# A change to a kernel

A Trainium2 kernel in raw Bass. Each change is traced through the code before it is run; then its result is given, and at the end why.

## The inputs

From the reference program:

~~~python
D_MODEL = 1024
BATCH = 1
SEQ = 256
DEPTH = 2
DEC_BATCH = 8
DEC_SEQ = 4
PAST_LEN = 2048
PAGE_SIZE = 128
A_WIDTH = D_MODEL
A_GROUPS = 8
A_GROUP_DIM = A_WIDTH // A_GROUPS
A_CHUNK = 128
R_HEADS = 4
R_QK_DIM = D_MODEL // R_HEADS
R_V_DIM = 2 * R_QK_DIM
R_QK_WIDTH = R_HEADS * R_QK_DIM
R_V_WIDTH = R_HEADS * R_V_DIM
R_CHUNK = 128
ROPE_BASE = 10000.0
IN_COLS = 2 * A_WIDTH + 2 * R_QK_WIDTH + 2 * R_V_WIDTH + 2 * D_MODEL
N_GROUPS = 4
EXPERTS_PER_GROUP = 8
N_EXPERTS = N_GROUPS * EXPERTS_PER_GROUP
TOP_K = 2
EXPERT_DIM = 256
EPS = 1e-6
kernel_name = "hybrid_gmlp_retention_hmoe_decode_step"
_drawn_inputs = setup_inputs
def setup_inputs(seed: int = 0) -> dict:
    key = jax.random.key(seed)
    ks = jax.random.split(key, 24)
    nrm = jax.random.normal
    D = D_MODEL
    f32 = jnp.float32
    return {
        "x_prompt": nrm(ks[0], (BATCH, SEQ, D), f32),
        "x_sample": nrm(ks[1], (DEC_BATCH, DEC_SEQ, D), f32),
        "state_ret": 0.05 * nrm(ks[2], (DEPTH, DEC_BATCH, R_HEADS, R_QK_DIM, R_V_DIM), f32),
        "c_prompt": nrm(ks[3], (BATCH, D), f32),
        "c_sample": nrm(ks[4], (DEC_BATCH, D), f32),
        "w_mod": 0.5 * D ** -0.5 * nrm(ks[5], (DEPTH, D, 6 * D), f32),
        "b_mod": 0.02 * nrm(ks[6], (DEPTH, 6 * D), f32),
        "norm1_g": 1.0 + 0.02 * nrm(ks[7], (DEPTH, D), f32),
        "w_in": D ** -0.5 * nrm(ks[8], (DEPTH, D, IN_COLS), f32),
        "ln_v_g": 1.0 + 0.02 * nrm(ks[9], (DEPTH, A_WIDTH), f32),
        "ln_v_b": 0.02 * nrm(ks[10], (DEPTH, A_WIDTH), f32),
        "w_s": A_CHUNK ** -0.5 * nrm(ks[11], (DEPTH, A_GROUPS, A_CHUNK, A_CHUNK), f32),
        "b_s": 1.0 + 0.02 * nrm(ks[12], (DEPTH, A_GROUPS, A_CHUNK), f32),
        "w_a_out": A_WIDTH ** -0.5 * nrm(ks[13], (DEPTH, A_WIDTH, D), f32),
        "w_b_out": R_V_WIDTH ** -0.5 * nrm(ks[14], (DEPTH, R_V_WIDTH, D), f32),
        "w_o": D ** -0.5 * nrm(ks[15], (DEPTH, D, D), f32),
        "norm2_g": 1.0 + 0.02 * nrm(ks[16], (DEPTH, D), f32),
        "w_router_group": D ** -0.5 * nrm(ks[17], (DEPTH, D, N_GROUPS), f32),
        "b_router_group": 0.01 * nrm(ks[18], (DEPTH, N_GROUPS), f32),
        "w_router_expert": D ** -0.5 * nrm(ks[19], (DEPTH, D, N_EXPERTS), f32),
        "b_router_expert": 0.01 * nrm(ks[20], (DEPTH, N_EXPERTS), f32),
        "w_gate": D ** -0.5 * nrm(ks[21], (DEPTH, N_EXPERTS, D, EXPERT_DIM), f32),
        "w_up": D ** -0.5 * nrm(ks[22], (DEPTH, N_EXPERTS, D, EXPERT_DIM), f32),
        "w_down": EXPERT_DIM ** -0.5 * nrm(ks[23], (DEPTH, N_EXPERTS, EXPERT_DIM, D), f32),
        "final_g": 1.0 + 0.02 * nrm(jax.random.fold_in(key, 99), (D,), f32),
    }
def setup_inputs(seed=0):
    import zlib
    import numpy as np
    out = dict(_drawn_inputs(seed))
    spreads = {}
    factors = {'ln_v_g': 2.761,
     'ln_v_b': 2.86,
     'b_s': 7.474,
     'norm2_g': 3.329,
     'b_router_group': 8.0,
     'b_router_expert': 6.963,
     'final_g': 2.856}
    for name, (base, spread) in spreads.items():
        noise = np.random.default_rng([zlib.crc32(name.encode()), seed]).standard_normal(out[name].shape)
        drawn = base * np.exp(spread * noise) if base else spread * noise
        out[name] = __import__('jax').numpy.asarray(drawn.astype(out[name].dtype))
    for name, factor in factors.items():
        out[name] = (out[name] * factor).astype(out[name].dtype)
    return out
~~~

## The kernel

This version passes the check below. Parts that the changes do not touch are left out, as marked.

~~~python
import math
from contextlib import ExitStack
import numpy as np
import concourse.bass as bass
from concourse import mybir
D = 1024
SEQ = 256
DEPTH = 2
NB, NT = 8, 4
NS = NB * NT
TOK = SEQ + NS
PAST = 2048
P = 128
KT = D // P
HEADS, DK, DV = 4, 256, 512
QKW, VW = HEADS * DK, HEADS * DV
GROUPS, PER_GROUP, FE = 4, 8, 256
NE = GROUPS * PER_GROUP
ROWS = 1 + NB
EPS = 1e-6
SLOT = 4096
RING = 4
CAP = 64
OCAP = 128
PACK = 2 * TOK
HGW = PACK + OCAP
SORTED = -(-PACK // P)
PAIRS = NE // 2
NOVER = (2 * TOK) // (CAP + 1)
MODS = 12
SLOT_STEPS = (
    [("mod", i) for i in range(MODS)] + [(kind, i) for kind in ("v", "u", "ga", "a", "q", "k") for i in range(2)]
    + [("vr", i) for i in range(4)] + [("gr", i) for i in range(4)] + [("st", i) for i in range(NB)]
    + [("gb", 0), ("gb", 1)] + [("b", i) for i in range(4)] + [("o", 0), ("o", 1)]
)
SLOT_OF = {s: n for n, s in enumerate(SLOT_STEPS)}
TOKEN_SLOTS = len(SLOT_STEPS)
MOE_SLOTS = NE // 2 * 3
LAYER_SLOTS = TOKEN_SLOTS + MOE_SLOTS
AHEAD = 6
LATE_FINAL = [(1, 2, 3), (1, 2, 3)]
def layer_steps(l):
    early = (
        [("mod", (0, 0)), ("mod", (0, 2)), ("fold", "first"), ("scale", "low"), ("affine", "low")]
        + [("va", "p0"), ("mod", (0, 1)), ("va", "p1"), ("mod", (0, 3)), ("va", "s"), ("fold", "start"), ("scale", "high"), ("affine", "high")]
    ) if l == 0 else [("affine", 1)]
    begin = [("rstd", 1)] + early
    gmlp = (
        [("v", 0), ("v", 1), ("u", 0), ("lnfold", 0), ("u", 1), ("lnfold", 1), ("mix", 0), ("mix", 1), ("ga", 0)]
# ... lines 50 to 56 stand in the diff
        spread += [step] + late[n:n + 1]
        if n == min(len(late), len(columns) - 1):
            spread += [("fold", "token"), ("scale", 2)]
    retention = (
        [("kts", 0), ("scs", 0), ("kt", 0), ("sc", 0)]
        + [("gr", 0), ("st", 0), ("gr", 1), ("st", 1), ("gr", 2), ("st", 2), ("gr", 3), ("st", 3)]
        + [("r1", 0), ("gb", 0), ("st", 4), ("y", 0), ("f", 0), ("fout", 0), ("kt", 1), ("sc", 1), ("st", 5), ("r1", 1), ("y", 1)]
        + [("kt", 2), ("sc", 2), ("st", 6), ("r1", 2), ("y", 2), ("kt", 3), ("sc", 3), ("st", 7), ("r1", 3), ("y", 3)] + ([] if 3 in LATE_FINAL[l] else [("f", 3), ("fout", 3)])
        + [("ysum", 0), ("gb", 1), ("bts", 0)] + [("bt", i) for i in range(8)]
        + [("gc", 1)] + [("b", i) for i in range(4)]
    )
    ahead = [("mod", (1, i)) for i in range(4)] if l == 0 else [("mod", (1, 10)), ("mod", (1, 11))]
# ... lines 69 to 75 stand in the diff
    return begin + gmlp + spread + retention + route
STEPS = [layer_steps(l) for l in range(DEPTH)]
LAST_MODS = [[("mod", (1, i)) for i in range(4, AHEAD)], []]
GROUPS_OF_MODS = {
# ... lines 80 to 88 stand in the diff
YBANK = 7
RIDE = P + NS
SEVEN_KINDS = ("u", "ga", "a", "q", "k", "vr", "gr")
SEVEN_TILES = ["m1", "m3", "c11", "m5", "m6", "m7", "m4"]
def seven(step):
    kind, i = step
    return kind in SEVEN_KINDS or kind == "b" or step == ("v", 1)
SEVEN_AT = {s: n for n, s in enumerate((l, s) for l in range(DEPTH) for s in STEPS[l] if seven(s))}
BENT_AT = {s: n for n, s in enumerate((l, s) for l in range(DEPTH) for s in STEPS[l] if seven(s) and s[0] in ("v", "u", "ga", "gr"))}
def tiles_of(step, l):
    kind, i = step
    if seven(step):
        return (["s"] if kind in ("v", "vr", "gr") else []) + SEVEN_TILES
    if kind in ("v", "vr", "gr"):
        return ["p0", "p1", "s"]
    if step == ("gb", 1):
        return ["c0", "c1"]
    if kind == "gc":
        return ["c2", "c3"]
    if kind in ("gb", "o"):
        return ["c0", "c1", "c2", "c3"]
    if kind == "mod":
        return ["modp"]
    if kind == "st":
        return [f"{dt}{h}" for dt in range(2) for h in range(HEADS)]
    if kind == "r1":
        return ["y0"]
    if kind == "y":
        return ["y1"]
    if kind == "f":
        return ["f0", "f1"]
    if kind == "htok":
        return ["lgt"] + [f"h{j}" for j in range(6)]
    if kind == "place":
        return ["pos", "cnt"]
    if kind == "gather":
        return [f"s{t}{half}" for t in range(SORTED) for half in range(2)]
    if kind in ("va", "ysum", "offsets", "ssq", "scale", "affine", "fold", "rstd", "busy", "fout"):
        return []
    if kind == "logits":
        return ["lg"]
    if kind == "ob":
        return ["ob"]
    return ["t"]
TILES, used = {}, [0] * 8
def use(key, b):
    TILES[key] = (b, used[b])
    used[b] += 1
turn, waiting = 0, None
def use_fold(b=None):
    global turn, waiting
    if waiting is not None:
        use((*waiting, "modt"), turn % 7 if b is None else b)
        turn += b is None
    waiting = None
for _l in range(DEPTH):
    if _l == 0:
        use((0, "ss1"), YBANK)
    for _s in STEPS[_l]:
        if _s[0] == "ssq":
            use((_l, "ss2"), YBANK)
        if _s == ("st", 0):
            use((_l, "ysample"), YBANK)
        for _t in tiles_of(_s, _l):
            if _t == "c11":
                use((_l, _s, _t), TILES[_l, _s, "m1"][0])
                continue
            use((_l, _s, _t), turn % 7)
            turn += 1
        if _s[0] == "mod" or _s[0] == "fold" and waiting is not None and FOLD_OF[waiting[1][1]][0:2] == (_l, _s[1]):
            use_fold(YBANK if _s in (("fold", "next"), ("fold", "gate")) else None)
        if _s[0] == "mod":
            waiting = (_l, _s)
    for _p in range(PAIRS):
        late = [("bc0", 2), ("bc1", 1), ("bc2", 3)] if _p == 0 else []
        for _t, _b in [("gu", _p % 2)] + late + [("t", 2), ("y0", 3), ("y1", 4)]:
            use((_l, ("pair", _p), _t), _b)
        if _p == PAIRS - 1:
            for _n, _s in enumerate(LAST_MODS[_l]):
                use((_l, _s, "modp"), _n)
# ... lines 169 to 174 left out
for _l in range(DEPTH):
    for _s in STEPS[_l]:
        kind, i = _s
        if kind == "mod":
# ... lines 179 to 183 left out
        elif _s in SLOT_OF and (_l, _s) not in LOADS:
# ... lines 185 to 198 left out
MOD_TURN = {m: n for n, m in enumerate(key[1][1] for key in LOADS if key[1][0] == "mod")}
# ... lines 200 to 205 left out
def row_of(key):
    l, step = key
    if step[0] == "mod":
        m, i = step[1]
        return m * LAYER_SLOTS + SLOT_OF["mod", i]
# ... lines 211 to 215 left out
for _name, _width in [
# ... lines 217 to 219 left out
    ("zeta", HEADS), ("zeta0", HEADS), ("zetas", NB), ("iota", PACK), ("iota4", 4), ("iota8", 8), ("iota32", NE),
# ... lines 221 to 239 left out
def constants():
# ... lines 241 to 274 left out
    put("iota", np.broadcast_to(np.arange(PACK), (P, PACK)))
# ... lines 276 to 301 left out
def build(nc, stream, consts, params, x_in, c_in, gfin, y_out, state_out, state_sample_out, v_out):
    f32, i32 = mybir.dt.float32, mybir.dt.int32
    ALU, ACT, AX = mybir.AluOpType, mybir.ActivationFunctionType, mybir.AxisListType
    with ExitStack() as ctx:
# ... lines 306 to 339 left out
        sorted_rows = [nc.dram_tensor(f"sorted_rows{l}", (PACK, D), f32).ap() for l in range(DEPTH)]
# ... lines 341 to 396 left out
        place = [0]
        def X(*shape):
            at = place[0]
            place[0] += int(np.prod(shape))
# ... lines 401 to 404 left out
        place[0] = KT * P + SLOT
        square = {1: W(place[0], KT, TOK), 2: W(SG_AT, KT, TOK)}
        hg = X(KT, HGW)
        ot1, ot2 = W(place[0], NOVER, NE), W(place[0] + NOVER * NE, NOVER, NE)
        pick12, above = W(place[0] + 2 * TOK, 2, 3, NE), W(place[0] + 2 * TOK + NOVER * NE, 3, NE)
# ... lines 410 to 418 left out
        xs.append(W(place[0], KT, P))
# ... lines 420 to 426 left out
        assert place[0] <= WORK
# ... lines 428 to 502 left out
        def wait_made(eng, key):
            b, u = TILES[key]
            eng.wait_ge(acc_ready[b], u + 1)
            return ps[b]
# ... lines 507 to 545 left out
        def _(sp):
# ... lines 547 to 563 left out
            for n in range(RING, len(LOADS)):
# ... lines 565 to 571 left out
                if LOADS[n][1] == ("pair", 0, 2):
                    layer = LOADS[n][0]
                    sp.wait_ge(sorted_stored, (layer + 1) * 16 * 6)
                    for t in range(SORTED):
                        rows = min(P, PACK - t * P)
# ... lines 577 to 596 left out
        def _(pool):
# ... lines 598 to 608 left out
            for l in range(DEPTH):
# ... lines 610 to 620 left out
                for step in STEPS[l]:
# ... lines 622 to 654 left out
                    elif kind == "place":
# ... lines 656 to 668 left out
                with pool.If(number > 0):
                    pool.wait_ge(sorted_stored, (l + 1) * 16 * 6)
                    wait_made(pool, (l, ("gather", 0), f"s{SORTED - 1}1"))
# ... lines 672 to 686 left out
        def _(pe):
# ... lines 688 to 817 left out
            for l in range(DEPTH):
                for step in STEPS[l]:
                    kind, i = step
                    if kind == "mod":
                        if l == 0 and step == ("mod", (0, 0)):
# ... lines 823 to 988 left out
                    elif kind == "busy":
# ... lines 990 to 992 left out
                    elif kind == "place":
# ... lines 994 to 1006 left out
                    elif kind == "ob":
                        pe.wait_ge(counts_ready, l * 3 + 2)
                        out = wait_free(pe, (l, step, "ob"))
                        mm(out[:, 0:NE], nn[0:NE, :], C("tri")[0:NE, 0:NE], True, True)
                        mm(out[:, NE:2 * NE], nbb[0:NE, :], C("tri")[0:NE, 0:NE], True, True)
                        made(mm(out[:, 2 * NE:3 * NE], nbb[0:NE, :], C("tri_incl")[0:NE, 0:NE], True, True), (l, step, "ob"))
                    elif kind == "gather":
                        for t in range(SORTED):
                            rows = min(P, PACK - t * P)
# ... lines 1016 to 1023 left out
                for p in range(PAIRS):
# ... lines 1025 to 1037 left out
                    if p == 0:
# ... lines 1039 to 1045 left out
                        with pe.If(number > 0):
                            wait_reads(pe, tiles(l, ("gather", 0), tiles_of(("gather", 0), l)) + tiles(l, pair, ["bc0", "bc1", "bc2"]))
# ... lines 1048 to 1107 left out
        def _(act):
# ... lines 1109 to 1114 left out
            def store_final(l, h):
                wait_reads(act, tiles(l, ("f", h), ("f0", "f1")))
# ... lines 1117 to 1151 left out
            def windows(l, p):
                if p == 0:
                    act.wait_ge(offsets_ready, l + 1)
                    wait_reads(act, tiles(l, ("gather", 0), [f"s{t}{half}" for t in range(3) for half in range(2)]))
                if p == 1:
                    wait_reads(act, tiles(l, ("gather", 0), [f"s{t}{half}" for t in range(3, SORTED) for half in range(2)]))
                    act.wait_ge(tables_ready, l + 1)
                at = [act.value_load(offi[0:1, 2 * p + q:2 * p + q + 1], min_val=0, max_val=PACK) for q in range(2)]
                for q in range(2):
                    last = apply(xs_of(p)[:, :, CAP * q:CAP * q + CAP], hg[:, :, bass.ds(at[q], CAP)], ACT.Copy)
# ... lines 1162 to 1166 left out
            for l in range(DEPTH):
                n_var = 3
                for step in STEPS[l]:
                    kind, i = step
                    if kind == "mod":
# ... lines 1172 to 1206 left out
                        for name in tiles_of(step, l):
                            out = wait_made(act, (l, step, name))
                            taken(apply(sgb[:, 4 * i + int(name[1]), :], out[:, 0:TOK], ACT.Sigmoid), (l, step, name))
                    elif kind in ("a", "q", "k", "b"):
                        first_partial(l, step)
                    elif kind == "vr":
                        if i == 0:
                            act.wait_ge(v_stored, l * 16 + 16)
                        out = wait_made(act, (l, step, "s"))
                        taken(apply(vrs[:, i * P:i * P + P], out[:, 0:P], ACT.Copy), (l, step, "s"))
                        first_partial(l, step)
                        wait_made(act, (l, step, "c11"))
                        taken(apply(parts_of(step)[0], out_of(l, step, "c11"), ACT.Copy), (l, step, "c11"))
                    elif kind == "gr":
                        out = wait_made(act, (l, step, "s"))
                        taken(apply(sgs[:, i * P:i * P + P], out[:, 0:P], ACT.Silu), (l, step, "s"))
                        first_partial(l, step)
                        bend(l, step, parts_of(step), ACT.Silu)
                    elif kind == "st" and i >= 1:
                        store_state(l, i - 1)
                    elif kind == "kts":
                        out = wait_made(act, (l, step, "t"))
                        taken(apply(kzs[:, :], out[:, 0:DK], ACT.Copy), (l, step, "t"))
                    elif kind == "kt":
                        out = wait_made(act, (l, step, "t"))
                        keys = (kz if i < 2 else kz_late[:, i - 2, :, :])
                        apply(keys[:, 0, :], out[:, 0:DK], ACT.Copy, scale=C("zeta0")[:, i:i + 1])
                        taken(apply(keys[:, 1, :], out[:, DK:2 * DK], ACT.Copy, scale=C("zeta")[:, i:i + 1]), (l, step, "t"))
                    elif kind in ("r1", "y"):
                        if kind == "r1":
                            if i >= 1 and i - 1 not in LATE_FINAL[l]:
                                store_final(l, i - 1)
                        c = 0 if kind == "r1" else 1
                        wait_reads(act, [(l, step, f"y{c}")])
                        act.wait_ge(rstd_ready, l * VARS + n_var + 1)
                        rows = sg[:, c, i * DV:i * DV + DV]
                        apply(rows, rows, ACT.Copy, scale=rstd[:, n_var % 2:n_var % 2 + 1]).then_inc(b_ready, 1)
                        n_var += 1
                    elif kind == "fout":
                        finals = [n for name, n in STEPS[l] if name == "fout"]
                        same = [n for n in finals[:finals.index(i)] if n % 2 == i % 2]
                        if same:
                            act.wait_ge(rf_stored, l * (16 * HEADS) + 16 * (finals.index(same[-1]) + 1))
                        for dt in range(2):
                            key = (l, ("f", i), f"f{dt}")
                            out = wait_made(act, key)
                            taken(apply(rf[:, i % 2, dt, :], out[:, :], ACT.Copy), key)
                        if i in LATE_FINAL[l]:
                            store_final(l, i)
                    elif kind == "ysum":
                        if 3 not in LATE_FINAL[l]:
                            store_final(l, 3)
                        store_state(l, NB - 1)
                        wait_reads(act, [(l, "ysample")])
                        act.wait_ge(rstd_ready, l * VARS + n_var + 1)
                        apply(sgs, sgs, ACT.Copy, scale=rstd[:, n_var % 2:n_var % 2 + 1]).then_inc(b_ready, 1)
                        n_var += 1
                    elif kind == "bts":
                        out = wait_made(act, (l, step, "t"))
                        for c in range(4):
                            dst = bT.rearrange("p (h c) t -> p h c t", c=4)[:, :, c, SAMPLES]
                            last = apply(dst, cut(out[:, c * P:c * P + P], HEADS, NS), ACT.Copy)
                        taken(last, (l, step, "t"))
                    elif kind == "bt" and i % 2 == 0:
                        out = wait_made(act, (l, step, "t"))
                        tt, q = i // 4, i % 4
                        taken(apply(bT[:, 4 * q:4 * q + 4, tt * P:tt * P + P], cut(out[:, :], 4, P), ACT.Copy), (l, step, "t"))
                    elif kind == "o":
                        if i == 0:
                            load_sqrt()
                        for f in range(4 * i, 4 * i + 4):
                            square_of(norm_of(l, 2), f)
                    elif kind == "logits":
                        out = wait_made(act, (l, step, "lg"))
                        apply(lgs[0:36, 0:2, :], cut(out[0:36, 0:SEQ], 2, P), ACT.Identity, bias=R("br")[0:36, :])
                        copies = cut(out[0:36, SAMPLES], 1, NS).broadcast_to([36, 4, NS])
                        taken(apply(cut(lgs[0:36, 2, :], 4, NS), copies, ACT.Identity, bias=R("br")[0:36, :]), (l, step, "lg"))
                    elif kind == "htok":
                        for j in range(6):
                            out = wait_made(act, (l, step, f"h{j}"))
                            tt, half = j // 2, j % 2
                            rows = TTILES[tt][1]
                            taken(apply(htok[0:rows, tt, half * 512:half * 512 + 512], out[0:rows, :], ACT.Copy), (l, step, f"h{j}"))
                    elif kind == "gather":
                        for n in range(2):
                            act.wait_ge(exp_in, l * 2 + n + 1)
                            if n == 0:
                                apply(eg, g4, ACT.Exp).then_inc(exp_out, 1)
                            else:
                                apply(col[:, 8, :], col[:, 7, :], ACT.Exp).then_inc(exp_out, 1)
                        for t in range(SORTED):
                            rows = min(P, PACK - t * P)
                            if t == 3:
                                windows(l, 0)
                            for half in range(2):
                                out = wait_made(act, (l, step, f"s{t}{half}"))
                                taken(apply(hg[:, 4 * half:4 * half + 4, t * P:t * P + rows], cut(out[:, :], 4, P)[:, :, 0:rows], ACT.Copy), (l, step, f"s{t}{half}"))
                assert n_var == VARS
                act.wait_ge(tables_ready, l + 1)
                first = act.value_load(novi[0:1, 0:1], min_val=0, max_val=DEPTH * NOVER)
                number = act.value_load(novi[0:1, 1:2], min_val=0, max_val=NOVER)
                for p in range(PAIRS):
                    pair = ("pair", p)
                    out = wait_made(act, (l, pair, "gu"))
                    silu_gate(out[:, :], hid[:, :, :], 4).then_inc(silu_ready, 1)
                    if p == 0:
                        for tt, rows in TTILES:
                            out = wait_made(act, (l, pair, f"bc{tt}"))
                            taken(apply(rows4[:, :, tt * P:tt * P + rows], cut(out[:, 0:4 * rows], 4, rows), ACT.Copy), (l, pair, f"bc{tt}"))
                        with act.If(number > 0):
                            wait_reads(act, tiles(l, ("gather", 0), [f"s{t}{half}" for t in range(3, SORTED) for half in range(2)]))
                            with act.Fori(0, number) as n:
                                o = first + n
                                at = act.value_load(otab[0:1, 3, bass.ds(n, 1)], min_val=0, max_val=PACK)
                                act.wait_ge(over_gu_made, o + 1)
                                apply(xs[0][:, :, :], hg[:, :, bass.ds(at, OCAP)], ACT.Copy).then_inc(over_xs_ready, 1)
                                act.wait_ge(over_gu_made, o + 2)
                                silu_gate(ps[2][:, :], over_hid, 4).then_inc(over_hidden, 1)
                                act.wait_ge(over_hidden, o * TURNS + 4)
                                apply(hidT[:, :], ps[3][:, 0:2 * P], ACT.Copy).then_inc(over_hidden, 1)
                                act.wait_ge(over_down_made, o + 2)
                                apply(yslot[:, 0:512], ps[4][:, :], ACT.Copy).then_inc(over_hidden, 1)
                    elif p + 2 < PAIRS:
                        windows(l, p + 2)
                    out = wait_made(act, (l, pair, "t"))
                    taken(apply(hidT[:, :], out[:, 0:2 * P], ACT.Copy), (l, pair, "t"))
                    if p == 0:
                        windows(l, 1)
                    out = wait_made(act, (l, pair, "y0"))
                    taken(apply(yslot[:, 0:512], out[:, :], ACT.Copy), (l, pair, "y0"))
                    if p == 0:
                        windows(l, 2)
                for step in LAST_MODS[l][0:1]:
                    mod_out(l, step)
                load_sqrt()
                for f in range(KT):
                    square_of(norm_of(l + 1, 1), f)
                root((l + 1, "ss1"))
                for step in LAST_MODS[l][1:]:
                    mod_out(l, step)
        @block.vector
        def _(dve):
            def settle():
                dve.drain()
            def moments_of(parts, n, l):
                if n >= 2:
                    dve.wait_ge(rstd_ready, l * VARS + n - 1)
                for m, ap in enumerate(parts):
                    dve.bn_stats(stats[:, m, :], ap)
                settle()
                dve.bn_aggr(moments[:, n % 2, :], stats[:, 0:len(parts), :]).then_inc(var_ready, 1)
            def layer_norm(rows, n, l, gain, offset):
                dve.wait_ge(rstd_ready, l * VARS + n + 1)
                m = n % 2
                dve.tensor_scalar(rows, rows, moments[:, m, 0:1], rstd[:, m:m + 1], ALU.subtract, ALU.mult)
                settle()
                dve.tensor_tensor(rows, rows, gain, ALU.mult)
                settle()
                dve.tensor_tensor(rows, rows, offset, ALU.add).then_inc(ln_ready, 1)
            def by_sequence(ap):
                return ap[:, :, SAMPLES].rearrange("p k (b t) -> p k b t", t=NT)
            def of_rows(ap):
                k = ap.shape[1]
                return ap[:, :, 1:ROWS].rearrange("p k (b o) -> p k b o", o=1).broadcast_to([P, k, NB, NT])
            waiting = []
            def take_mod(group=None):
                if not waiting or group is not None and FOLD_OF[waiting[0][1][1]][0:2] != group:
                    return
                key = (*waiting.pop(), "modt")
                l, i = key[1][1]
                bias = (R("bmod") if l == 0 else bias_next)[:, 4 * i:4 * i + 4].rearrange("p (f o) -> p f o", o=1).broadcast_to([P, 4, ROWS])
                dst = mod_of(l)[:, 4 * i:4 * i + 4, :]
                parts = wait_made(dve, key)[:, :].rearrange("p (c j r) -> p c r j", c=4, j=4)[:, :, 0:ROWS, :]
# ... lines 1380 to 1481 left out
                    key = (l, ("pair", p), f"c{ft}")
                    out = wait_made(dve, key)
                    taken(dve.tensor_tensor(hT[:, ft, :], hT[:, ft, :], out[:, 0:TOK], ALU.add), key)
            def spread(ap, n):
                return ap.rearrange("p (t o) -> p t o", o=1).broadcast_to([ap.shape[0], ap.shape[1], n])
            def over_tokens(ap):
                return ap.rearrange("p (o n) -> p o n", o=1).broadcast_to([P, 3, ap.shape[1]])
            def first_largest(best, index, hot, values, work_, iota):
                n = iota.shape[1]
                dve.tensor_reduce(best, values, op=ALU.max, axis=AX.X)
                settle()
                dve.tensor_tensor(work_, values, spread(best, n), ALU.is_equal)
                settle()
                dve.tensor_tensor(work_, work_, over_tokens(iota), ALU.mult)
                settle()
                dve.tensor_reduce(index, work_, op=ALU.min, axis=AX.X)
                settle()
                if hot is not None:
                    dve.tensor_tensor(hot, over_tokens(iota), spread(index, n), ALU.is_equal)
                    settle()
            best, gi, gsum, gw, m1, i1, i2 = (col[:, n, :] for n in range(7))
            delta, ex, m2, den = (col[:, n, :] for n in range(7, 11))
            i12, e12 = col[:, 5:7, :], col[:, 11:13, :]
            def choose(l):
                key = (l, ("htok", 0), "lgt")
                out = cut(wait_made(dve, key)[:, 0:192], 3, 64)
                groups = out[:, :, 0:GROUPS]
                first_largest(best, gi, g4b, groups, g4, C("iota4"))
                dve.tensor_tensor(g4, groups, spread(best, GROUPS), ALU.subtract).then_inc(exp_in, 1)
                experts = out[:, :, GROUPS:36].rearrange("p t (g e) -> p t g e", g=GROUPS)
                hot = g4b.rearrange("p t (g o) -> p t g o", o=1).broadcast_to([P, 3, GROUPS, PER_GROUP])
                taken(dve.tensor_tensor(prod.rearrange("p t (g e) -> p t g e", g=GROUPS), experts, hot, ALU.mult), key)
                settle()
                dve.tensor_reduce(ein, prod.rearrange("p t (g e) -> p t e g", g=GROUPS), op=ALU.add, axis=AX.X)
                settle()
                first_largest(m1, i1, oh8, ein, oh8b, C("iota8"))
                dve.scalar_tensor_tensor(e2, oh8, -3.0e38, ein, ALU.mult, ALU.add)
                settle()
                first_largest(m2, i2, None, e2, oh8b, C("iota8"))
                gi2 = cut(gi, 1, 3).broadcast_to([P, 2, 3])
                dve.scalar_tensor_tensor(e12, gi2, float(PER_GROUP), i12, ALU.mult, ALU.add)
                settle()
                every = C("iota32").rearrange("p (a b e) -> p a b e", a=1, b=1).broadcast_to([P, 2, 3, NE])
                each = e12.rearrange("p c (t o) -> p c t o", o=1).broadcast_to([P, 2, 3, NE])
                dve.tensor_tensor(oh12, every, each, ALU.is_equal)
                dve.tensor_tensor(pick12, every, each, ALU.is_gt)
                settle()
                dve.tensor_tensor(cnt, oh1, oh2, ALU.add)
                dve.tensor_tensor(above, pick12[:, 0, :, :], pick12[:, 1, :, :], ALU.add).then_inc(counts_ready, 1)
                dve.tensor_tensor(delta, m2, m1, ALU.subtract).then_inc(exp_in, 1)
            def places(l):
                key = (l, ("place", 0), "pos")
                out = wait_made(dve, key)
                pos = out[:, 0:3 * NE].rearrange("p (a t e) -> p a t e", a=1, e=NE)
                dve.tensor_tensor(pick12, pos.broadcast_to([P, 2, 3, NE]), oh12, ALU.mult)
                settle()
                dve.tensor_reduce(packed, pick12, op=ALU.add, axis=AX.X)
                settle()
                dve.tensor_copy(cut(packed_rows[:, :], 2, 3), packed).then_inc(packed_ready, 1)
                taken(dve.tensor_copy(prod, cut(out[:, 0:3 * NE], 3, NE)), key)
                key = (l, ("place", 0), "cnt")
                out = wait_made(dve, key)
                dve.tensor_copy(nn[0:NE, :], out[0:NE, 0:1].broadcast_to([NE, P]))
                dve.tensor_scalar(diff[0:NE, 0:1], out[0:NE, 0:1], float(CAP), None, ALU.is_gt)
                taken(dve.tensor_scalar(diff[0:NE, 1:2], out[0:NE, 0:1], float(CAP + OCAP), None, ALU.is_gt), key)
                settle()
                dve.tensor_tensor(diff[0:NE, 2:3], diff[0:NE, 0:1], diff[0:NE, 1:2], ALU.add)
                settle()
                dve.tensor_copy(nbb[0:NE, :], diff[0:NE, 2:3].broadcast_to([NE, P])).then_inc(counts_ready, 1)
                dve.wait_ge(exp_out, l * 2 + 1)
                dve.tensor_reduce(gsum, eg, op=ALU.add, axis=AX.X)
                settle()
                dve.reciprocal(gw, gsum)
                dve.wait_ge(exp_out, l * 2 + 2)
                dve.tensor_scalar(den, ex, 1.0, None, ALU.add)
                settle()
                dve.reciprocal(den, den)
                settle()
                dve.tensor_tensor(vals[:, :, 2], den, gw, ALU.mult)
                settle()
                dve.tensor_tensor(vals[:, :, 3], vals[:, :, 2], ex, ALU.mult)
                wait_made(dve, (l, ("htok", 0), "h5"))
                dve.memset(hT[:, :, :], 0.0)
                dve.memset(hg[:, :, PACK:HGW], 0.0)
            def offsets(l):
                key = (l, ("ob", 0), "ob")
                out = wait_made(dve, key)
                taken(dve.tensor_copy(obe, cut(out[:, 0:3 * NE], 3, NE)), key)
                settle()
                dve.tensor_copy(offi[:, :], obe[0:1, 0, :]).then_inc(offsets_ready, 1)
                dve.tensor_tensor(slots, prod, over_tokens(obe[:, 0, :]), ALU.subtract)
                settle()
                dve.tensor_scalar(diff, obe[:, 1, :], float(OCAP), float(NE * CAP - CAP), ALU.mult, ALU.add)
                dve.tensor_scalar(picked, slots, float(CAP), None, ALU.is_ge)
                settle()
                dve.tensor_tensor(diff, diff, C("base32"), ALU.subtract)
                settle()
                dve.tensor_tensor(picked, picked, over_tokens(diff), ALU.mult)
                dve.tensor_tensor(slots, slots, over_tokens(C("base32")), ALU.add)
                settle()
                dve.tensor_tensor(slots, slots, picked, ALU.add)
                settle()
                for n, one in enumerate((oh1, oh2)):
                    dve.tensor_tensor(picked, slots, one, ALU.mult)
                    settle()
                    dve.tensor_reduce(vals[:, :, n], picked, op=ALU.add, axis=AX.X)
                    settle()
                dve.wait_ge(rf_stored, (l + 1) * 16 * HEADS)
                for tt, rows in TTILES:
                    eye = C("ident")[0:rows, 0:rows].rearrange("p (o t) -> p o t", o=1).broadcast_to([rows, 4, rows])
                    last = dve.tensor_tensor(diag[0:rows, 4 * tt:4 * tt + 4, 0:rows], eye, spread(vals[0:rows, tt, :], rows), ALU.mult)
                last.then_inc(counts_ready, 1)
                def over_blocks(ap):
                    return ap.rearrange("p (o e) -> p o e", o=1).broadcast_to([1, NOVER, NE])
                number = C("novr")[0:1, :].rearrange("p (o e) -> p o e", e=1).broadcast_to([1, NOVER, NE])
                dve.tensor_tensor(ot1[0:1, :, :], over_blocks(obe[0:1, 1, :]), number, ALU.is_le)
                dve.tensor_tensor(ot2[0:1, :, :], over_blocks(obe[0:1, 2, :]), number, ALU.is_gt)
                settle()
                dve.tensor_tensor(ot1[0:1, :, :], ot1[0:1, :, :], ot2[0:1, :, :], ALU.mult)
                settle()
                dve.tensor_scalar(rowoff[0:1, :], obe[0:1, 1, :], float(-OCAP), float(CAP), ALU.mult, ALU.add)
                settle()
                dve.tensor_tensor(rowoff[0:1, :], rowoff[0:1, :], obe[0:1, 0, :], ALU.add)
                settle()
                for n, table in enumerate((C("gurow"), C("drow"), C("dhalf"), rowoff)):
                    dve.tensor_tensor(ot2[0:1, :, :], ot1[0:1, :, :], over_blocks(table[0:1, :]), ALU.mult)
                    settle()
                    dve.tensor_reduce(otf[0:1, n, :], ot2[0:1, :, :], op=ALU.add, axis=AX.X)
                    settle()
                dve.scalar_tensor_tensor(otf[0:1, 3, :], C("novr")[0:1, :], float(OCAP), otf[0:1, 3, :], ALU.mult, ALU.add)
                settle()
                dve.tensor_copy(otab[:, :, :], otf[0:1, :, :])
                dve.tensor_tensor(novf[:, 0:1], novf[:, 0:1], novf[:, 1:2], ALU.add)
                settle()
                dve.tensor_copy(novf[:, 1:2], obe[0:1, 2, NE - 1:NE])
                settle()
                dve.tensor_copy(novi[:, :], novf[:, :])
                dve.tensor_copy(slotcol[:, :], C("slotcol"))
                settle()
                dve.nop().then_inc(tables_ready, 1)
            for s in (over_gu_made, over_hidden, over_down_made, over_sum_taken):
                dve.sem_inc(s, 1)
            dve.wait_ge(setup_done, 2)
            for l in range(DEPTH):
                n_var = 3
                for step in STEPS[l]:
                    kind, i = step
                    if kind == "mod":
                        if l == 0 and step == ("mod", (0, 0)):
                            dve.wait_ge(head_loaded, 48)
                        take_mod()
                        waiting.append((l, step))
                    elif kind == "fold":
                        take_mod((l, i))
                    elif kind == "scale":
                        scale(l, i)
                    elif kind == "rstd":
                        if step == ("rstd", 1) and l == 0:
                            dve.wait_ge(x_loaded, 16)
                            invert((0, "ss1"))
                            samples(l, i, 0)
                            for k in range(KT):
                                prompt(k)
                        else:
                            invert((l, f"ss{i}"))
                            for k in range(KT):
                                prompt(k)
                                if k < 3:
                                    settle()
                                    samples(l, i, k)
                            if i == 1:
                                for last in LAST_MODS[l - 1]:
                                    waiting.append((l - 1, last))
                                    take_mod()
                    elif kind == "affine":
                        if i in ("low", "high"):
                            for part_n in (1, 2):
                                samples(l, i, part_n)
                                settle()
                    elif step == ("v", 0):
                        dve.wait_ge(affine_ready, norm_of(l, 1) * KT + KT)
                        token_sums(hT, sums_h)
                    elif step == ("u", 0):
                        join(l, step, *parts_of(step)[1:])
                    elif step == ("u", 1):
                        turn_weights(l, step)
                        layer_norm(vn[:, 1, :], 1, l, R("lng"), R("lnb"))
                        join(l, step, *parts_of(step)[1:])
                    elif kind == "ga":
                        turn_weights(l, step)
                        if i == 1:
                            token_sums(uT, sums_u)
                        join(l, step, *parts_of(step)[1:])
                    elif kind == "vr":
                        if i == 0:
                            dve.wait_ge(v_stored, l * 16 + 16)
                        turn_weights(l, step)
                        join(l, step, *parts_of(step)[1:])
                    elif kind == "gr":
                        turn_weights(l, step)
                        join(l, step, *parts_of(step)[1:])
                    elif step == ("v", 1):
                        turn_weights(l, step)
                        join(l, step, *parts_of(step)[1:])
                        turn_first(l, ("u", 0))
                        dve.wait_ge(rest_loaded, 32)
                        dve.wait_ge(params_loaded[l], 16)
                        for tt in range(2):
                            settle()
                            wait_reads(dve, [(l, ("v", 0), f"p{tt}")])
                            dve.wait_ge(bent, BENT_AT[l, step] + 1)
                            moments_of([vn[:, tt, 0:512], vn[:, tt, 512:1024]], tt, l)
                        settle()
                        wait_reads(dve, [(l, ("v", s), "s") for s in range(2)])
                        dve.bn_stats(stats[:, 0, :], work[:, VV_AT + 2 * D:VV_AT + 2 * D + 2 * P])
                        settle()
                        dve.bn_aggr(moments[:, 2, :], stats[:, 0:1, :]).then_inc(fold_ready, 1)
                        turn_rest(l, ("u", 0))
                        layer_norm(vn[:, 0, :], 0, l, R("lng"), R("lnb"))
                    elif step == ("lnfold", 0):
# ... lines 1702 to 1827 left out
                    elif kind == "place":
# ... lines 1829 to 1894 left out
def kernel(**inputs):
# ... lines 1896 to 1909 left out
    for l in range(DEPTH):
        for (kind, i), n in SLOT_OF.items():
            if kind == "mod":
# ... lines 1913 to 1988 left out
~~~

## The check

Each version is built for the chip and then run in the instruction-level simulator with its race detector on. The run must end, and the outputs must be finite and agree with the reference within bounds. A version can fail by a data race, a semaphore race, a deadlock, NaN or inf, wrong values, a read of memory that it has not written, or a refusal by the build. The simulator fills memory that was never written with NaN and refuses most reads of bytes that still belong to an earlier tile. The race detector takes semaphore waits and drains, with what follows from them, as order. Queue order serves between TensorE's matmuls and transposes, except in the row-tile case below; on another engine it does not order a compute instruction's write after an earlier compute instruction's read, whatever the distance. It also counts as data races, when nothing orders them, two engines on one PSUM bank and 32-partition quadrant, reads included; two matmuls from different row tiles of one tiling mode into one bank and quadrant; and two Pool instructions in which different Q7 cores both read or both write the same 16 partitions, the cores being counted from each operand's start partition. A wait on an engine's compute instruction covers its earlier compute instructions. Most reads of SBUF or PSUM bytes last written under another tensor's name are refused, padding included.

## Change 1, to the kernel above

~~~diff
--- before.py
+++ after.py
@@ -50,7 +50,7 @@
         + [("mix", 2), ("mix", 3)] + [("mixs", j) for j in range(4)]
         + [("ga", 1), ("a", 0), ("a", 1)]
     )
-    late = [("mod", (l, i)) for i in (range(4, MODS) if l == 0 else range(AHEAD, 10))]
+    late = [("mod", (l, i)) for i in (range(4, MODS) if l == 0 else range(AHEAD + 2, 10))]
     columns = [(kind, i) for kind in ("q", "k") for i in range(2)] + [("vr", i) for i in range(4)]
     spread = []
     for n, step in enumerate(columns):
@@ -69,7 +69,7 @@
     group = ("fold", "next" if l == 0 else "gate")
     route = (
         [("ssq", 2), ("o", 0), ("o", 1), ahead[0], ("rstd", 2), ahead[1], ("f", 2), ("affine", 2), ("fout", 2), ("logits", 0), ("htok", 0)]
-        + ([("f", 1), ("fout", 1), ("place", 0), ahead[2], ahead[3], ("ob", 0), ("f", 3), ("fout", 3), ("busy", 9)] if l == 0
+        + ([("f", 1), ("fout", 1), ("place", 0), ahead[2], ahead[3], ("ob", 0), ("f", 3), ("fout", 3), ("mod", (1, AHEAD)), ("mod", (1, AHEAD + 1))] if l == 0
            else [("f", 3), ("fout", 3), ("place", 0), ("f", 1), ("fout", 1), ("ob", 0), ("busy", 19)])
         + [("gather", 0), ("offsets", 0), group]
     )
@@ -80,9 +80,9 @@
     (0, "first"): [(0, 0), (0, 2)],
     (0, "start"): [(0, 1), (0, 3)],
     (0, "token"): [(0, i) for i in range(4, MODS)],
-    (1, "token"): [(1, i) for i in range(AHEAD, 10)],
+    (1, "token"): [(1, i) for i in range(AHEAD + 2, 10)],
     (1, "gate"): [(1, 10), (1, 11)],
-    (0, "next"): [(1, i) for i in range(4)],
+    (0, "next"): [(1, i) for i in range(4)] + [(1, AHEAD), (1, AHEAD + 1)],
     (0, "last"): [(1, i) for i in range(4, AHEAD)],
 }
 FOLD_OF = {m: (l, name, n) for (l, name), group in GROUPS_OF_MODS.items() for n, m in enumerate(group)}
~~~

### Trace

1. The diff by hunk. Hunk 1: layer 1's `late` shrinks from mods 6..9 to 8, 9, so `("fold", "token")` and `("scale", 2)` move earlier. Hunk 2: in layer 0's `route`, `("busy", 9)` gives way to `("mod", (1, 6))` and `("mod", (1, 7))`, just before `("gather", 0)`; this adds loads, `modp`/`modt` PSUM tiles and ACT, PE and DVE work. Hunk 3: `(1, "token")` becomes [8, 9]; `(0, "next")` becomes mods 0..3, 6, 7.

2. Hunk 1, layer 1. `len(late)` is 2 and `columns` has 8 entries. n=0 gives q0 and mod 8; n=1 gives q1 and mod 9; n=2 gives k0, then fold token and scale 2; n=7 adds only vr3. Both scale mods 8 and 9 precede scale 2, and the fold follows mod 9. Each layer 1 mod still appears once: 0..3, 6, 7 in layer 0's route, 4, 5 in `LAST_MODS`, 8..11 in layer 1. Nothing is lost.

3. Hunk 3. Is the last fold of the group still taken? At `("fold", "next")` the waiting mod is (1,7), whose `FOLD_OF` is (0, "next", 5), so `use_fold(YBANK)` and `take_mod((0, "next"))` both match. Index 5 stays below the 7 reached by the eight-member token group. The `mod_out` buffer lines are left out.

4. Are layer 0's mods 6, 7 overwritten while still wanted? `mod_of` is left out, but affine 2 precedes logits and htok, and the place work depends on those results. The new DVE writes come after that chain, so even a shared buffer gives no evident early overwrite.

5. Loads. The tail becomes mod12, mod13, mod16, mod17, pair00, pair01, pair02. With `RING = 4`, pair02 reuses mod16's slot, which PE consumes before gather. The SP's sorted-row loads therefore do not wait on gather itself, and the load order has no cycle by itself.

6. PSUM turns. `use(..., turn % 7)` rotates seven banks. A mod step uses its `modp`, then the previous mod's `modt`. From place in layer 0, relative to bank r=0:
 - place: pos 0, cnt 1
 - mod12: modp 2, modt of mod11 3
 - mod13: modp 4, modt of mod12 5
 - ob 6
 - f3: f0 0, f1 1
 - mod16: modp 2, modt of mod13 3
 - mod17: modp 4, modt of mod16 5

 The `modt` of mod13 thus takes the bank of mod11's `modt`, exactly seven turns later. Before the change, the tiles at those turns were s00 and s01 of gather.

7. Who frees mod11's `modt`? DVE: at `kind == "mod"`, `take_mod()` pops the previous mod. Mod11 is taken at DVE's step mod12, after its place step. `places(l)` contains `dve.wait_ge(exp_out, l * 2 + 1)` and `dve.wait_ge(exp_out, l * 2 + 2)`, values 1 and 2 in layer 0. The call under `elif kind == "place":` is left out, but the function's name, its `("place", 0)` tiles and the `counts_ready` needed by ob put it there.

8. Who raises `exp_out`? Only ACT under `kind == "gather"`, at its start. ACT reaches it after its steps mod12, mod13, fout 3 and now mod16 and mod17. Does ACT need PE in the new steps? ACT evacuates `modp` through `mod_out`, so mod17 needs PE's modp of mod17.

9. Does ob already block? No: `counts_ready` for `nbb` is incremented before the `exp_out` wait, and pos and cnt are `taken` before it as well, so ob and both f3 tiles proceed. PE then makes modp of mod16 in bank 2, whose reader is ACT. Next it wants mod13's `modt` in bank 3 and must wait for DVE's read of mod11's `modt`. DVE sits in `places` waiting for `exp_out` 1. ACT finishes mod16 and waits for modp of mod17, which PE issues after the blocked fold. ACT never reaches gather. The cycle is PE → DVE → ACT → PE.

10. Did the earlier version have that cycle? There PE stalled at s01 for the same DVE read, but ACT had only fout 3 before gather, so it sent `exp_out` and DVE went on. The two new mods sit between place and that increment, which closes the ring. Queue depth does not help: the Trainium skill's PSUM page says matmuls start and complete in program order, and its tensor page that only LDWEIGHTS is pulled ahead.

11. Removing `("busy", 9)` drops PE work whose body is left out; its `tiles_of` is empty, so it takes no turn in the bank count.

12. Weighing: the cycle follows from the fixed bank rotation and the queue orders, so it holds on every schedule. What stays unseen includes the placement of the `places` call and ACT's mod body. No data race, wrong value or refused operand shows up earlier. The forecast is a hang in layer 0 before gather.

Verdict before the run: it deadlocks (chance of passing: 9 in 100).

### Result

The version deadlocked.

~~~text
DeadlockException: Deadlock detected!
simulate(): machine quiescent with 24 timeline(s) still parked — deadlock:
  core 0 I-12016: parked on SemWait { wait: SyncWait { sync_type: semaphore, id: 162, ant_name: Some("exp_out"), wait_mode: sem_ge_imm, wait_value: Some(1), wait_reg: None }, receive_overhead_ns: 7 }
  core 0 I-181: parked on SemWait { wait: SyncWait { sync_type: semaphore, id: 117, ant_name: Some("acc_ready4"), wait_mode: sem_ge_imm, wait_value: Some(51), wait_reg: None }, receive_overhead_ns: 0 }
  core 0 I-3731: parked on SemWait { wait: SyncWait { sync_type: semaphore, id: 124, ant_name: Some("acc_free3"), wait_mode: sem_ge_imm, wait_value: Some(47), wait_reg: None }, receive_overhead_ns: 29 }
  core 0 I-743: parked on SemWait { wait: SyncWait { sync_type: semaphore, id: 167, ant_name: Some("tables_ready"), wait_mode: sem_ge_imm, wait_value: Some(1), wait_reg: None }, receive_overhead_ns: 8 }
  core 0 I-8908: parked on SemWait { wait: SyncWait { sync_type: semaphore, id: 117, ant_name: Some("acc_ready4"), wait_mode: sem_ge_imm, wait_value: Some(51), wait_reg: None }, receive_overhead_ns: 8 }
[cut]
~~~

## Trying a fix

Step 9 found this ring: `exp_out` >= 1 is the wait in `places`, `acc_free3` >= 47 the blocked `modt` of bank 3, `acc_ready4` >= 51 the `modp` of `("mod", (1, 7))`. The repair must send `exp_out` before the new mods, so ACT raises it at `place`.

~~~diff
--- before.py
+++ after.py
@@ -1288,5 +1288,5 @@
                             rows = TTILES[tt][1]
                             taken(apply(htok[0:rows, tt, half * 512:half * 512 + 512], out[0:rows, :], ACT.Copy), (l, step, f"h{j}"))
-                    elif kind == "gather":
+                    elif kind == "place":
                         for n in range(2):
                             act.wait_ge(exp_in, l * 2 + n + 1)
@@ -1295,4 +1295,5 @@
                             else:
                                 apply(col[:, 8, :], col[:, 7, :], ACT.Exp).then_inc(exp_out, 1)
+                    elif kind == "gather":
                         for t in range(SORTED):
                             rows = min(P, PACK - t * P)
~~~

Both `exp_in` increments come from `choose`, which needs no ACT step after `htok`, so ACT can answer at `place` and DVE then frees bank 3. In `gather`, `s00` now follows `ob` in its bank, but DVE reads `ob` without waiting for `gather`. The `exp_in` and `exp_out` counts per layer stay the same. Left open are a hidden ACT branch for `place`, and buffers behind the moved mods that the deadlock kept from being exercised. A pass is likelier than not. Chance of passing: 75 in 100.

The patched version failed with a data race.

~~~text
RaceCondition: Single-core race (core 0)
READ(work) without proper synchronization with prior op WRITE(work) which is DVE instruction #610, but this READ is only synchronized with DVE instructions through #602.
Prior Instruction I-12029 : DVE Memset out=[dt.float32@work_set+5696:[[16128, 128], [704, 8], [1, 128]]] mode=Const constant=0 
Current Instruction I-3713 :  PE Matmult wait:S[acc_free0]>=48 out=[dt.float32@ps0_set:[[512, 128], [1, 512]]] in=[dt.float32@work_set+8448:[[16128, 128], [1, 512]], dt.float32@prm_set+576:[[5281, 128], [1, 128]]] start_tensor_calc=True stop_tensor_calc=False tile_size=(128, 128) tile_position=(0, 0) 
~~~

### A second try, on top of the first

The first fault is gone, but its patch fell short: the old `exp_out`, raised after ACT's `fout` 3, also held back DVE's `memset` of `hg[:, :, PACK:HGW]`. `hg` starts at 1024 + 4096 = 5120 with rows of 704, so the `Memset` starts at 5696; its fifth row covers 8512 to 8639. The PE `Matmult` reads 8448 to 8959 into bank 0. By the count of step 6 that is most likely `f0` of `("f", 3)`, reading value rows that `hg` overlays. Raised at `place`, `exp_out` no longer orders the two. Layer 1 has the same slip with `("f", 1)`, which follows its `place`. The repair must make DVE wait for that last `f`. Waiting for ACT's reads of its tiles, beside the `exp_out` wait, restores the old order.

~~~diff
--- before.py
+++ after.py
@@ -1551,4 +1551,5 @@
                 dve.tensor_copy(nbb[0:NE, :], diff[0:NE, 2:3].broadcast_to([NE, P])).then_inc(counts_ready, 1)
                 dve.wait_ge(exp_out, l * 2 + 1)
+                wait_reads(dve, tiles(l, ("f", 3 if l == 0 else 1), ("f0", "f1")))
                 dve.tensor_reduce(gsum, eg, op=ALU.add, axis=AX.X)
                 settle()
~~~

ACT takes `f0` and `f1` in `fout` after PE made them, so the `memset` now follows those reads in both layers. No ring returns: pos, cnt and the `counts_ready` that `ob` needs are released before the new wait, and `fout` comes before the new mods on ACT. PE can reach the last `f`, as it did before the change. The risk is a further overlay or mod buffer in the steps not yet run, in layer 1 above all. Chance of passing: 77 in 100.

The patched version passed the check.

The run confirms that the ring is gone and the race does not show in either layer; a chip was not tried. The two patches together cure both faults and keep the change. The wait orders more than the message asks for, as the old `exp_out` did: the gate arithmetic and the `hT` `memset` also wait for `fout`, though the message shows the need only for the `hg` `memset`. "The repair must send" is too strong: DVE could take the fold first. That `f` reads value rows under `hg` rests on left-out lines.

## Why change 1 failed

The rule for the ring comes from the code: an increment must not be queued behind work that needs the reader held by its wait. Before the change, after mods (1, 2) and (1, 3) ACT had only `("fout", 3)` before gather, so it released DVE.

The rule for the second fault: a semaphore that moves earlier takes with it the order that it gave to later writes. ACT raised `exp_out` after its read of the last `f`, and that kept the `hg` tail write behind PE's reads; the race message confirms that this order was lost. Nothing else printed held the write there.

A chip would hang too on the ring: the Trainium skill's page on debugging hangs names unsatisfiable semaphore waits, and its PSUM page keeps matmuls in program order.

The trace in hindsight. The forecast was right. Steps 6 to 9 decided it, and step 10 explained why the earlier version ran. Steps 7 and 8 rested on left-out lines, the call of `places` and ACT's mod branch; the deadlock message supports both. Step 10 saw that the increment came after `fout` 3, but not that the `hg` write leaned on this order. Steps 3, 4, 5 and 11 leave the mod buffers, load order and busy body unprinted; the patched version keeps those edits and passed, which settles them for the check only.

To carry over. When steps that take rotating PSUM tiles are inserted between a wait and the increment that meets it, find each tile's previous owner one rotation back, seven turns here. If that owner's reader is held behind the wait, check that the increment does not need the tile or work queued after it. When the increment is moved earlier to cure this, check which later writes its old place kept in order.
